# A change to a kernel

A Trainium2 kernel in raw Bass. Each change is traced through the code before it is run; then its result is given, and at the end why.

## The inputs

From the reference program:

~~~python
D_MODEL = 1024
BATCH = 1
SEQ = 512
DEPTH = 1
DEC_BATCH = 8
DEC_SEQ = 4
PAST_LEN = 2048
PAGE_SIZE = 128
HEAD_DIM = 64
RWKV_HEADS = D_MODEL // (2 * HEAD_DIM)
C_A = RWKV_HEADS * HEAD_DIM
R_DECAY = 32
R_ICLR = 32
R_GATE = 96
RW_IN = 3 * C_A + R_DECAY + R_ICLR + R_GATE
NSA_HEADS = D_MODEL // (2 * HEAD_DIM)
NSA_KV_HEADS = 2
NSA_GROUP = NSA_HEADS // NSA_KV_HEADS
C_B = NSA_HEADS * HEAD_DIM
KV_W = 2 * NSA_KV_HEADS * HEAD_DIM
CMP_LEN = 32
CMP_STRIDE = 16
CMP_RATIO = CMP_LEN // CMP_STRIDE
CMP_HIDDEN = HEAD_DIM
SEL_BLOCK = 64
N_SEL = 16
WINDOW = 512
Q_BLOCK = 64
OFF_Q = RW_IN
OFF_KVC = OFF_Q + C_B
OFF_KVS = OFF_KVC + KV_W
OFF_KVW = OFF_KVS + KV_W
OFF_NG = OFF_KVW + KV_W
OFF_MG = OFF_NG + 3 * NSA_HEADS
N_IN = OFF_MG + 2 * D_MODEL
N_GROUPS = 4
EXPERTS_PER_GROUP = 8
N_EXPERTS = N_GROUPS * EXPERTS_PER_GROUP
TOP_K = 2
D_EXPERT = D_MODEL // 2
MOE_BLOCK = 128
RMS_EPS = 1e-6
GN_EPS = 64e-5
NEG_INF = -1e30
FORCE_SCORE = 1e6
F32 = jnp.float32
~~~

The reference program's inputs, by name, type and shape:

~~~text
x_prompt: float32 [1, 512, 1024]
x_sample: float32 [8, 4, 1024]
cache_cmp_kv: float32 [1, 160, 128, 2, 2, 64]
cache_slc_kv: float32 [1, 160, 128, 2, 2, 64]
cache_win_kv: float32 [1, 8, 512, 2, 2, 64]
state_wkv: float32 [1, 8, 8, 64, 64]
state_shift: float32 [1, 8, 1696]
page_table: int32 [8, 16]
norm1: float32 [1, 1024]
w_in: float32 [1, 1024, 5048]
mu_shift: float32 [1, 1696]
w0: float32 [1, 512]
w_decay_up: float32 [1, 32, 512]
a0: float32 [1, 512]
w_iclr_up: float32 [1, 32, 512]
w_gate_up: float32 [1, 96, 512]
k_k: float32 [1, 512]
k_a: float32 [1, 512]
r_k: float32 [1, 8, 64]
ln_x_w: float32 [1, 512]
ln_x_b: float32 [1, 512]
q_norm: float32 [1, 64]
kc_norm: float32 [1, 64]
ks_norm: float32 [1, 64]
kw_norm: float32 [1, 64]
cmp_pe_k: float32 [1, 32, 64]
cmp_w1_k: float32 [1, 32, 64, 64]
cmp_b1_k: float32 [1, 64]
cmp_w2_k: float32 [1, 64, 64]
cmp_pe_v: float32 [1, 32, 64]
cmp_w1_v: float32 [1, 32, 64, 64]
cmp_b1_v: float32 [1, 64]
cmp_w2_v: float32 [1, 64, 64]
w_branch_a: float32 [1, 512, 1024]
w_branch_b: float32 [1, 512, 1024]
w_out: float32 [1, 1024, 1024]
norm2: float32 [1, 1024]
w_route_group: float32 [1, 1024, 4]
b_route_group: float32 [1, 4]
w_route_expert: float32 [1, 1024, 32]
b_route_expert: float32 [1, 32]
w_exp_gate: float32 [1, 32, 1024, 512]
w_exp_up: float32 [1, 32, 1024, 512]
w_exp_down: float32 [1, 32, 512, 1024]
~~~

## The kernel

This version passes the check below. Parts that the changes do not touch are left out, as marked.

~~~python
from contextlib import ExitStack
import concourse.bass as bass
from concourse import mybir
import numpy as np
F32 = mybir.dt.float32
F32R = mybir.dt.float32r
I32 = mybir.dt.int32
U32 = mybir.dt.uint32
ALU = mybir.AluOpType
ACT = mybir.ActivationFunctionType
AX_X = mybir.AxisListType.X
P = 128
D = 1024
KC = D // P
TPR, NB, TS = 512, 8, 4
TSM = NB * TS
T = TPR + TSM
TH = T // 2
HD = 64
RW_IN = 1696
CH = 64
NCH = TPR // CH + 1
TP = NCH * CH
LV = 5
PAGE, NPAGES, PAST = 128, 16, 2048
NKC_P = (TPR - 32) // 16 + 1
# ... lines 27 to 36 left out
JG = 6
NGATE = 2 * JG
LATE_CONSTS = ("ident", "ones", "before", "iota_e", "egroup", "iota_o", "slotval", "outside", "iota_c")
def shape_constants():
# ... lines 41 to 58 left out
    start = np.where(tok < TPR, tok % CH == 0, tok % TS == 0)
# ... lines 60 to 103 left out
class Chain:
    def __init__(self, eng, sem):
        self.eng, self.sem, self.n = eng, sem, 0
    def __call__(self, ins):
        self.n += 1
        ins.then_inc(self.sem, 1)
        self.eng.wait_ge(self.sem, self.n)
def in_halves(ps):
    return ps.rearrange("p (b n) -> p b n", b=2)[:, :, 0:TH]
def two(ap):
    return ap.rearrange("p (b n) -> p b n", b=2)
def project_inputs(nc, io, PS, sem, cst, z, scr):
    with ExitStack() as ctx:
        def t(name, shape, dt=F32):
            return ctx.enter_context(nc.sbuf_tensor(name, shape, dt))
# ... lines 119 to 167 left out
        with nc.Block() as block:
# ... lines 169 to 189 left out
            def _(pool):
                nc.gpsimd.memset(z[:, 12:14, :], 0.0).then_inc(zeroed, 1)
                n_st = [0] * NEV
                for k, (s, kind, i, rows, width) in enumerate(tok_units):
# ... lines 194 to 196 left out
                    if i == 4:
                        for j, (at, wd) in enumerate(quarters[kind]):
# ... lines 199 to 201 left out
                            elif kind == "kvcs":
                                pool.dma_start(io["kvc" if j < 2 else "kvs"][r, at % 256:at % 256 + wd], ev[q, e, 0:wd]
# ... lines 204 to 211 left out
                    elif kind == "kvcs":
                        pool.dma_start(io["kvc"][r, :], ev[0:rows, e, 0:256]).then_inc(stored[e], 16)
                        pool.dma_start(io["kvs"][r, :], ev[0:rows, e, 256:512]).then_inc(stored[e], 16)
# ... lines 215 to 229 left out
            def _(pe):
# ... lines 231 to 238 left out
                for i, (s, kind, a, m, b) in enumerate(units):
# ... lines 240 to 242 left out
                    if kind == "T":
                        if i >= 2:
                            pe.wait_ge(evac_act if i % 2 == 0 else evac_dve, i // 2)
                        for n in range(2):
                            for c in range(KC):
                                if i == 0 and n == 0:
                                    pe.wait_ge(h_ready, c + 1)
                                last = nc.tensor.matmul(out[:, n], w[:, s % NW, c, a:a + m], hT[:, c, n * TH:n * TH + TH],
                                                        start=(c == 0), stop=(c == KC - 1))
                    else:
# ... lines 253 to 255 left out
                        for c in range(KC):
                            if a == 4:
                                for j, (at, wd) in enumerate(quarters[kind]):
                                    last = nc.tensor.matmul(quarter_psum(i)[TSM * j:TSM * j + TSM, 0:wd], hT[:, c, TPR:T],
# ... lines 260 to 266 left out
                for n in range(2):
                    for c in range(KC):
                        last = nc.tensor.matmul(in_halves(PS[:, 3072:4096])[:, n], wgate[:, 0, c, :],
                                                hT[:, c, n * TH:n * TH + TH], start=(c == 0), stop=(c == KC - 1))
# ... lines 271 to 349 left out
def gate_rows(io, u, n=1):
    return io["y2_dram"].rearrange("r n -> (r n)").rearrange("(u p t) -> p u t", p=P, t=T)[:, u:u + n]
def rwkv(nc, io, PS, sem, cst, z, hold, table, scr):
    Pm = io["P"]
    with ExitStack() as ctx:
        def t(name, shape, dt=F32):
            return ctx.enter_context(nc.sbuf_tensor(name, shape, dt))
# ... lines 357 to 470 left out
        with nc.Block() as block:
            @block.sync
            def _(sp):
# ... lines 474 to 488 left out
                sp.dma_start(table[:], io["page_table"]).then_inc(cw_in, 16)
# ... lines 490 to 500 left out
                sp.dma_start(io["oa_dram"], BD[:, :, 0:T]).then_inc(out_dma, 16)
# ... lines 502 to 504 left out
            def shift_rows(eng, link, cs):
                n = cs.stop - cs.start
                link(eng.tensor_tensor(zm(cs)[:, :, 1:TPR], z[:, cs, 0:TPR - 1], z[:, cs, 1:TPR], ALU.subtract))
                link(eng.tensor_scalar(zm(cs)[:, :, 0:1], z[:, cs, 0:1], -1.0, None, ALU.mult))
                zs = z[:, cs, TPR:T].rearrange("p c (b t) -> p c b t", t=TS)
                zms = zm(cs)[:, :, TPR:T].rearrange("p c (b t) -> p c b t", t=TS)
                for c in range(n):
                    link(eng.tensor_tensor(zms[:, c, :, 1:TS], zs[:, c, :, 0:TS - 1], zs[:, c, :, 1:TS], ALU.subtract))
                link(eng.tensor_tensor(zms[:, :, :, 0], shift[:, cs], zs[:, :, :, 0], ALU.subtract))
            @block.gpsimd
            def _(pool):
# ... lines 516 to 529 left out
                for at, end, n in ((0, TPR, CH), (TPR, T, TS)):
# ... lines 531 to 536 left out
            def _(dve):
# ... lines 538 to 541 left out
                link(V.tensor_copy(lastz[:, :, 0:1], z[:, :, TPR - 1:TPR]))
                link(V.tensor_copy(lastz[:, :, 1:1 + NB], z[:, :, TPR + TS - 1:T:TS]))
# ... lines 544 to 699 left out
            def _(act):
# ... lines 701 to 731 left out
                A(wc[:, :, 0:8], L[:, :, CH - 1:TPR:CH], ACT.Exp)
                A(wc[:, :, 8:16], L[:, :, TPR + TS - 1:T:TS], ACT.Exp).then_inc(exps, 1)
# ... lines 734 to 772 left out
            def _(pe):
                M = nc.tensor.matmul
                def gates(u):
# ... lines 776 to 778 left out
                    for n in range(2):
                        for c in range(KC):
                            last = M(gate_ps(u)[:, n], wgate[:, u % 2, c, :], hT[:, c, n * TH:n * TH + TH],
# ... lines 782 to 824 left out
                def grams(c):
                    ts = slice(c * CH, (c + 1) * CH)
                    if c == NCH - 1:
                        pe.wait_ge(s0_in, 16)
                        pe.wait_ge(g1_out, c)
                        for pr in range(4):
                            for b in range(NB):
                                for h in halves:
                                    s4 = slice(TPR + TS * b, TPR + TS * b + TS)
# ... lines 834 to 969 left out
                        level_t(middle, 4)
                tk = tok[(NCH - 1) % 2]
                for pr in range(4):
                    pe.wait_ge(exp_out, pr + 1)
                    if pr >= 2:
                        pe.wait_ge(sf_out, pr - 1)
                    for h in halves:
                        o = 512 * (pr % 2)
                        M(PS[h, o:o + 512], tk[h, 1, pr], expd[pr % 2][h, 0], start=True, stop=False)
                        last = M(PS[h, o:o + 512], tk[h, 2, pr], expd[pr % 2][h, 1], start=False, stop=True)
                    last.then_inc(sf_mm, 1)
                pe.wait_ge(gn_ready, 1)
                pe.wait_ge(sf_out, 4)
                for pr in range(4):
                    for c in range(NCH):
                        for h in halves:
# ... lines 986 to 994 stand in the diff
                src = pool[bass.ds(page, 1)].rearrange("a p k t -> p (a k) t")
                eng.dma_start(dst(b, 4 * i + j), src).then_inc(arrived, 16)
def compress(nc, io, PS, sem, cst, hold, table, kcT_p, vc_p, kcT_s, vc_s):
    with ExitStack() as ctx:
        def t(name, shape, dt=F32):
            return ctx.enter_context(nc.sbuf_tensor(name, shape, dt))
        NRAW, NPAIR = 5, NB // 2
        w1, w2, pe2, gain = compress_weights(hold)
        rows = t("c_rows", [P, 4, 256])
        cols = t("c_cols", [P, 2, 32, NKC_P + 1])
        raw = t("c_raw", [P, NRAW, NPAGES, 2, PAGE])
        byl = t("c_byl", [P, 2, 2, 16, 2, P])
        bias = t("c_bias", [P, 1])
        hid0, hid = t("c_hidp", [P, 2, NKC_P]), [t(f"c_hid{h}", [P, 2, 2 * NKC_S]) for h in range(2)]
        kraw = t("c_kraw", [P, 2, 2, P])
        ksq = t("c_ksq", [P, 2, P])
# ... lines 1011 to 1013 left out
        arrived, arrived_pool = ([sem(f"c_arrived{q}{b}") for b in range(NB)] for q in ("", "_pool"))
# ... lines 1015 to 1019 left out
        half = (slice(0, HD), slice(HD, P))
# ... lines 1021 to 1031 left out
        def load_sequence(eng, b, first, count, landed):
            if b >= NRAW:
                eng.wait_ge(sorted_out, 2 * (b - NRAW + 1))
            n = count // 2
            with eng.Fori(0, 2) as i:
                pages = [eng.value_load(table[0:1, bass.ds(n * i + (b * NPAGES + first + j), 1)], min_val=0,
                                        max_val=io["cmp_pool"].shape[0] - 1) for j in range(n)]
                for j, page in enumerate(pages):
                    src = io["cmp_pool"][bass.ds(page, 1)].rearrange("a p k t -> p (a k) t")
                    dst = raw[:, b % NRAW, bass.ds(n * i + (first + j), 1)].rearrange("p a k t -> p (a k) t")
                    eng.dma_start(dst, src).then_inc(landed[b], 16)
        with nc.Block() as block:
            @block.sync
            def _(sp):
                sp.dma_start(rows[:], io["kvc"][0:TPR, :].rearrange("(i p) n -> p i n", p=P)).then_inc(rows_in, 16)
                for b in range(NB):
                    load_sequence(sp, b, 0, 6, arrived)
# ... lines 1049 to 1053 left out
            def _(pe):
# ... lines 1055 to 1062 left out
                def first(r):
# ... lines 1064 to 1067 left out
                    for l in range(32):
                        for g in range(2):
                            for kv in range(2):
                                if r == 0:
                                    rhs, out = cols[half[g], kv, l, :], hidden_ps(r, g)[half[kv], 0:NKC_P + 1]
                                else:
                                    o = l // 16
                                    rhs = byl[half[g], (r - 1) % 2, kv, l % 16, :, o:o + NKC_S]
                                    out = hidden_ps(r, g)[half[kv], 0:2 * NKC_S]
                                last = M(out, w1[half[g], kv, l, :], rhs, start=(l == 0), stop=(l == 31))
# ... lines 1078 to 1112 left out
            def _(act):
                A = nc.scalar.activation
                load_sequence(act, 0, 12, 4, arrived)
# ... lines 1116 to 1121 left out
                def hidden(r):
                    n = sequences(r) * length(r)
                    act.wait_ge(hid_mm, r + 1)
                    for g in range(2):
                        for kv in range(2):
                            A(hidden_of(r)[half[g], kv, 0:n], hidden_ps(r, g)[half[kv], 0:n], ACT.Silu,
                              bias=bias[half[kv], 0:1]).then_inc(hid_out, 1)
# ... lines 1129 to 1132 left out
                load_sequence(act, 1, 12, 4, arrived)
# ... lines 1134 to 1136 left out
                for b in range(2, 5):
                    load_sequence(act, b, 12, 4, arrived)
                load_sequence(act, 5, 12, 4, arrived)
                hidden(1)
                root(1)
                load_sequence(act, 6, 12, 4, arrived)
                load_sequence(act, 7, 12, 4, arrived)
# ... lines 1144 to 1147 left out
            def _(dve):
# ... lines 1149 to 1151 left out
                def by_position(b):
                    q = b // 2
                    dve.wait_ge(arrived[b], 16 * 10)
# ... lines 1155 to 1199 left out
                for kv, name in enumerate(("b1k", "b1v")):
                    link(V.tensor_tensor(bias[half[kv], 0:1], hidden_ps(0, 0)[half[kv], NKC_P:NKC_P + 1], io["P"](name)[half[kv]],
# ... lines 1202 to 1215 left out
def prompt_attention(nc, io, PS, sem, cst, kcT_p, vc_p, table, kv, wkv):
    with ExitStack() as ctx:
        def t(name, shape, dt=F32):
            return ctx.enter_context(nc.sbuf_tensor(name, shape, dt))
# ... lines 1220 to 1223 left out
        qT = t("a_qT", [P, 4, TPR])
        kT = t("a_kT", [P, 2, TPR])
        E = t("a_E", [P, 3, 2, TPR])
# ... lines 1227 to 1231 left out
        obT = t("a_obT", [P, 4, TPR])
        half = (slice(0, HD), slice(HD, P))
# ... lines 1234 to 1242 left out
        pv_mm, o_mm, o_out = sem("a_pv_mm"), sem("a_o_mm"), sem("a_o_out")
# ... lines 1244 to 1253 left out
        with nc.Block() as block:
            @block.sync
            def _(sp):
# ... lines 1257 to 1260 left out
                for br, src in enumerate((io["kvs"], io["kvw"])):
                    rr = src[0:TPR, :].rearrange("(i p) n -> p i n", p=P)
                    sp.dma_start(krow[:, br], rr[:, :, 0:P]).then_inc(k_in, 16)
                sp.dma_start(gate[:], io["gate_dram"][0:TPR, :].rearrange("(i p) (b h) -> p i b h", p=P, b=3)).then_inc(v_in, 16)
                for br, src in enumerate((io["kvs"], io["kvw"])):
                    rr = src[0:TPR, :].rearrange("(i p) n -> p i n", p=P)
                    sp.dma_start(vrow[:, br], rr[:, :, P:256]).then_inc(v_in, 16)
                for b in range(4):
                    sp.dma_start(wkv[:, b], io["win_kv"][b]).then_inc(ahead, 16)
                load_pages(sp, table, lambda b, i: kv[:, b, bass.ds(i, 1)].rearrange("p a k t -> p (a k) t"),
                           io["slc_pool"], 0, ahead)
                sp.dma_start(io["win_s"][:, 0:508], io["win_cache"][:, TS:512]).then_inc(stored, 16)
                sp.dma_start(io["win_s"][:, 508:512], io["kvw"][TPR:T, :].rearrange("(b t) n -> b t n", b=NB)
                             ).then_inc(stored, 16)
                sp.wait_ge(o_out, 4)
                for g in range(2):
                    for a in range(2):
                        sp.dma_start(io["ob_dram"][half[a], 2 * g:2 * g + 2, 0:TPR], obT[half[g], a:4:2, :]
                                     ).then_inc(stored, 16)
                sp.wait_ge(stored, 96)
                sp.wait_ge(ahead, 16 * (4 + 4 * NPAGES))
            @block.tensor
            def _(pe):
# ... lines 1284 to 1296 left out
                for m in range(4):
                    for i in range(4):
                        for g in range(2):
                            o = NKC_P * (4 * i + m)
                            last = M(psC[:, g, o:o + NKC_P], qT[half[g], m, i * P:i * P + P], kcT_p[half[g], g, :],
                                     start=True, stop=True)
                last.then_inc(c_mm, 1)
                def scores(k):
# ... lines 1305 to 1308 left out
                    for g in range(2):
                        last = M(psS(k)[:, g, 0:n], qT[half[g], m, i * P:i * P + P], kT[half[g], br, 0:n],
# ... lines 1311 to 1330 left out
                def values(i, br):
                    for g in range(2):
                        pe.wait_ge(turn_out[g], 8 * i + 4 * br + 4)
                    if br == 0:
# ... lines 1335 to 1337 left out
                        for g in range(2):
                            M(psO(i)[half[g]], vc_p[0:NKC_P, half[g]], pcT[0:NKC_P, i, g].rearrange("p m q -> p (m q)"),
                              start=True, stop=False)
                    for j in range(i + 1):
                        for g in range(2):
                            last = M(psO(i)[half[g]], vrow[:, br, j, half[g]],
                                     pT_of(i, br, g)[:, j].rearrange("p m q -> p (m q)"),
                                     start=False, stop=(br == 1 and j == i))
                    last.then_inc(pv_mm if br == 0 else o_mm, 1)
# ... lines 1347 to 1356 left out
            def _(dve):
# ... lines 1358 to 1402 left out
                def turned(k):
                    i, br, m = units[k]
                    dve.wait_ge(turn_mm[1], k + 1)
                    if k >= 8:
                        dve.wait_ge((pv_mm, o_mm)[br], i)
# ... lines 1408 to 1429 left out
            def _(act):
# ... lines 1431 to 1449 left out
                def turned(k):
                    i, br, m = units[k]
                    act.wait_ge(turn_mm[0], k + 1)
                    if k >= 8:
                        act.wait_ge((pv_mm, o_mm)[br], i)
# ... lines 1455 to 1459 left out
                def output(i):
                    act.wait_ge(o_mm, i + 1)
# ... lines 1462 to 1472 left out
def sample_tiles(nc, ctx):
    def t(name, shape, dt=F32):
        return ctx.enter_context(nc.sbuf_tensor(name, shape, dt))
    return dict(kv=t("s_kv", [P, 4, NPAGES, 2, PAGE]), qrow=t("s_qrow", [TSM, 512]), nrow=t("s_nrow", [TSM, 2, 256]),
# ... lines 1477 to 1481 left out
def attend_and_merge(nc, block, io, PS, sem, cst, kcT_s, vc_s, table, kv_first, wkv, sa, wk, x1, first, big, second, xe,
                     slots, toks, late, w_in, routed):
    with ExitStack() as ctx:
        def t(name, shape, dt=F32, c=ctx):
            return c.enter_context(nc.sbuf_tensor(name, shape, dt))
        hT, oT, mT = (big[:, KC * T * i:KC * T * (i + 1)] for i in range(3))
        hT, mT = (a.rearrange("p (c t) -> p c t", c=KC) for a in (hT, mT))
        oT = oT.rearrange("p (k c t) -> p k c t", k=2, c=4)
# ... lines 1490 to 1492 left out
        gv = first[0][:, 0:NGB * 2 * TH].rearrange("p (b k t) -> p b k t", b=NGB, k=2)
        gv_in, wl_in = [sem(f"m_gv_in{b}") for b in range(NGB)], sem("m_wl_in")
        NWB = 3
        wb = xe[:, 0:8 * NWB * P].rearrange("p (j k c n) -> p j k c n", j=NWB, k=2, c=4)
        sg = t("m_sg", [P, 2, 2, TH])
# ... lines 1498 to 1513 left out
        h_in, o_in, small_in = sem("m_h_in"), [sem("m_o_in0"), sem("m_o_in1")], sem("m_small_in")
        wb_in = [[sem(f"m_wb_in{b}_{k}") for k in range(2)] for b in range(NWB)]
        wo_in = sem("m_wo_in")
        gates_mm, sig_out, merged = sem("m_gates_mm"), sem("m_sig_out"), sem("m_merged")
        out_mm, x1_ready, xn_ready = sem("m_out_mm"), sem("m_x1_ready"), sem("m_xn_ready")
        sq_out, root_in, root_out, rstd_ready = sem("m_sq_out"), sem("m_root_in"), sem("m_root_out"), sem("m_rstd_ready")
        turn_mm, turn_out, wr_ready = sem("m_turn_mm"), sem("m_turn_out"), sem("m_wr_ready")
        h2_ready, h2_stored, first_stored = sem("m_h2_ready"), routed["h2_stored"], routed["first_stored"]
        lg_mm, lg_out = sem("m_lg_mm"), sem("m_lg_out")
        oh_ready, rank_mm, hot_ready, table_mm = sem("m_oh_ready"), sem("m_rank_mm"), sem("m_hot_ready"), sem("m_table_mm")
        xe_zeroed = sem("m_xe_zeroed")
        toks_ready = routed["toks_ready"]
        dchain = sem("m_dchain")
        rows = [min(P, T - i * P) for i in range(5)]
        order = (4, 0, 1, 2, 3)
        kvs = (kv_first, sa["kv"])
        late_win = kv_first[:, 3].rearrange("p c k n -> p (c k n)").rearrange("p (b c n) -> p b c n", b=4, c=8)
        qrow, nrow, gate, Q, nT, gr, g3, Es, Ew, Ec, mx, sm, pT, nTp, pcT, imp0, imp, top, ot, o64, obT = (
            sa[k] for k in ("qrow", "nrow", "gate", "Q", "nT", "gr", "g3", "Es", "Ew", "Ec", "mx", "sm", "pT", "nTp", "pcT",
                            "imp0", "imp", "top", "ot", "o64", "obT"))
# ... lines 1534 to 1547 stand in the diff
        turns = ([5, 5, 5, 5, 2], [4, 4, 4, 4, 4, 2])
# ... lines 1549 to 1554 stand in the diff
            base = 1024 * (u % 2) if u < NEARLY else 2048 * (u % 2) + 1024
            return PS[:, base:base + 1024].rearrange("p (k t) -> p k t", k=2)[:, :, 0:TH]
        def gate_ps(u):
            return PS[:, 2048 * (u % 2):2048 * (u % 2) + 1024].rearrange("p (k t) -> p k t", k=2)[:, :, 0:TH]
        def turn_at(hf, rnd):
            return 1024 * (rnd % 2) if hf == 0 else 2048 + 512 * (rnd % 2)
        def load_branch(eng, v):
            j = units[v][1] if v < NEARLY else JG + v - NEARLY
            if v >= NWB:
                eng.wait_ge(gates_mm, v - NWB + 1)
            for k in range(2):
                eng.dma_start(wb[:, v % NWB, k], io["w_branch"][k, j]).then_inc(wb_in[v % NWB][k], 16)
            if v < NEARLY:
                n = units[v][0]
                if v >= NGB:
                    eng.wait_ge(merged, v - NGB + 1)
                eng.dma_start(gv[:, v % NGB], gate_rows(io, 2 * j, 2)[:, :, n * TH:n * TH + TH]).then_inc(gv_in[v % NGB], 16)
        def logits_ps(p):
            return PS[0:rows[order[p]], 3072 + 512 * (p % 2):3072 + 512 * (p % 2) + 36]
        osm, osm_out = sg[0:TSM].rearrange("p a b n -> p (a b n)")[:, 0:D], sem("m_osm_out")
        @block.sync
        def _(sp):
            sp.dma_start(qrow[:], io["q_dram"][TPR:T, :]).then_inc(rows_in, 16)
# ... lines 1578 to 1594 stand in the diff
            sp.wait_ge(merged, NEARLY)
            for m in range(3):
                sp.dma_start(first[m][:], expert_matrix(io, m, 0)).then_inc(w_in[0][m], 16)
            sp.wait_ge(gates_mm, 2 * KC)
            for m in range(2):
                sp.dma_start(X[m], expert_matrix(io, m, 1)).then_inc(w_in[1][m], 16)
            for p in range(4):
                i = order[p]
                sp.wait_ge(h2_ready, p + 1)
                sp.dma_start(io["h2_dram"][i * P:i * P + rows[i], :], h2[0:rows[i], p]
                             ).then_inc(h2_stored if p else first_stored, 16)
            sp.wait_ge(out_mm, 9)
# ... lines 1607 to 1615 stand in the diff
            for i in range(5):
                pool.dma_start(x1[0:rows[i], i, :], io["x"][i * P:i * P + rows[i], :]).then_inc(small_in, 16)
            pool.wait_ge(gates_mm, 2 * KC)
            nc.gpsimd.memset(xe[0:CAP, :], 0.0).then_inc(xe_zeroed, 1)
            pool.wait_ge(xe_zeroed, 1)
        @block.tensor
        def _(pe):
            M, X = nc.tensor.matmul, nc.tensor.transpose
            def unit(u):
                n, j = units[u]
# ... lines 1626 to 1631 stand in the diff
                    pe.wait_ge(merged, NEARLY)
                elif u >= 2:
                    pe.wait_ge(merged, u - 1)
                for k in range(2):
                    if j >= JG:
                        for c in range(KC):
                            M(gate_ps(u)[:, k], wg[:, j - JG, k, c, :], hT[:, c, ns], start=(c == 0), stop=(c == KC - 1))
                    pe.wait_ge(wb_in[v % NWB][k], 16 * (v // NWB + 1))
                    if u == 0:
                        pe.wait_ge(o_in[k], 16)
                    for c in range(4):
                        last = M(product_ps(u)[:, k], wb[:, v % NWB, k, c, :], oT[:, k, c, ns], start=(c == 0), stop=(c == 3))
                last.then_inc(gates_mm, 1)
            def tiles(hf):
                return [(b, slice(32 * b, 32 * b + 32), Q[:, 4 * hf + b, :]) for b in range(4)]
            def small(hf):
# ... lines 1648 to 1654 left out
                last.then_inc(small_mm, 1)
            def window_scores(hf):
                for b, r, q in tiles(hf):
                    last = M(PS[r, WINB[hf]:WINB[hf] + 512], q, late_win[:, b, 0:8:2] if hf else wkv[:, b, :, 0, :], start=True, stop=True)
                last.then_inc(win_mm, 1)
# ... lines 1660 to 1686 left out
            def values(hf):
                kv = kvs[hf]
# ... lines 1689 to 1693 left out
                for c in range(4):
                    for b, r, q in tiles(hf):
                        M(PS[r, OB + P:OB + 2 * P], pT[:, 16 + c, r], late_win[:, b, 2 * c + 1] if hf else wkv[:, b, c, 1],
# ... lines 1697 to 1701 left out
                last.then_inc(o_mm, 1)
# ... lines 1703 to 1709 left out
            for br in range(2):
                last = X(PS[:, 128 + 32 * br:160 + 32 * br], nrow[:, br, 0:P], id32)
            last.then_inc(prep_mm, 1)
            pe.wait_ge(prep_out, 1)
            small(0)
            window_scores(0)
            for c in range(4):
                for b, r, q in tiles(0):
                    last = M(PS[r, 512 * c:512 * c + 512], q, kvs[0][:, b, 4 * c:4 * c + 4, 0, :], start=True, stop=True)
            last.then_inc(sel_mm, 1)
            turn_cmp(0)
            importance(0)
            turn_rows(0)
            values(0)
            turn_back(0)
            pe.wait_ge(small_used, 1)
# ... lines 1726 to 1747 stand in the diff
            turn_rows(1)
            values(1)
            unit(5)
            turn_back(1)
            for u in range(JG, 2 * KC):
                unit(u)
            pe.wait_ge(merged, 2 * KC)
            pe.wait_ge(wo_in, 32)
            pe.wait_ge(wr_ready, 1)
            def project_samples():
                for c in range(KC):
                    for j in range(4):
                        last = M(PS[TSM * j:TSM * j + TSM, 3584:3840], mT[:, c, TPR:T],
                                 wo[j // 2][:, c, 256 * (j % 2):256 * (j % 2) + 256], start=(c == 0), stop=(c == KC - 1))
                last.then_inc(out_mm, 1)
            def project(i, hf, cs):
# ... lines 1764 to 1797 left out
            def table(p):
# ... lines 1799 to 1812 left out
            for q in (2, 3, 4):
# ... lines 1814 to 1818 left out
                if q == 2:
                    table(0)
                project(i, 0, range(4, 8))
                project(i, 1, range(0, 4))
                rank(q - 1)
                project(i, 1, range(4, 6))
                turn(q, 0)
                project(i, 1, range(6, 8))
                table(q - 1)
            turn(4, 1)
            logits(4)
            rank(4)
            table(4)
        @block.scalar
        def _(act):
            A = nc.scalar.activation
            def cmp_exp(hf):
                act.wait_ge(cexp_in, hf + 1)
                A(Ec[:, 0:NKC_S], Ec[:, 0:NKC_S], ACT.Exp, bias=mx[:, 0:1], scale=0.125,
                  accum_out=sm[:, 0:1]).then_inc(cexp_out, 1)
            def row_exp(hf):
# ... lines 1840 to 1856 stand in the diff
                A(Es[:, 512 * c:512 * c + 512], PS[:, at:at + 512], ACT.Copy).then_inc(score_out, 1)
            row_exp(1)
            for u in range(NEARLY, 2 * KC):
                n = u % 2
                act.wait_ge(gates_mm, u + 1)
                if u >= NEARLY + 2:
                    act.wait_ge(merged, u - 1)
                A(sg[:, n], gate_ps(u), ACT.Sigmoid).then_inc(sig_out, 1)
            act.wait_ge(out_mm, 1)
            for j in range(4):
                A(osm[:, 256 * j:256 * j + 256], PS[TSM * j:TSM * j + TSM, 3584:3840], ACT.Copy).then_inc(osm_out, 1)
            def turned(p, h):
                r = rows[order[p]]
                act.wait_ge(turn_mm, 2 * p + h + 1)
                if p >= 2:
                    act.wait_ge(lg_mm, p - 1)
# ... lines 1873 to 1908 left out
        def _(dve):
            link = Chain(dve, dchain)
            V = nc.vector
            def merge_unit(u):
                n, j = units[u]
                if u < NEARLY:
                    dve.wait_ge(gv_in[u % NGB], 16 * (u // NGB + 1))
                    dve.wait_ge(gates_mm, u + 1)
                    g = gv[:, u % NGB]
                else:
                    dve.wait_ge(sig_out, u - NEARLY + 1)
                    g = sg[:, u % 2]
                link(V.tensor_tensor(g, g, product_ps(u), ALU.mult))
                V.tensor_tensor(mT[:, j, n * TH:n * TH + TH], g[:, 0], g[:, 1], ALU.add).then_inc(merged, 1)
            def cmp_rows(hf):
                dve.wait_ge(small_mm, hf + 1)
                link(V.tensor_tensor(gr[:], PS[:, GATEC[hf]:GATEC[hf] + 24], cst["rowhead"], ALU.mult))
                link(V.reduce_sum(g3[:], gr[:].rearrange("p (b h) -> p b h", b=3), AX_X))
                link(V.tensor_copy(Ec[:, 0:NKC_S], PS[:, CMPC[hf]:CMPC[hf] + NKC_S]))
                link(V.reduce_max(mx[:, 0:1], Ec[:, 0:NKC_S], AX_X))
                link(V.tensor_scalar(mx[:, 0:1], mx[:, 0:1], -0.125, None, ALU.mult))
                dve.sem_inc(cexp_in, 1)
            def window_rows(hf):
                new = cst["new_s"][:, hf * TSM:hf * TSM + TSM]
                dve.wait_ge(win_mm, hf + 1)
# ... lines 1934 to 1941 stand in the diff
                link(V.reciprocal(sm[:, 0:1], sm[:, 0:1]))
                link(V.tensor_scalar(Ec[:, 0:NKC_S], Ec[:, 0:NKC_S], sm[:, 0:1], None, ALU.mult))
                dve.sem_inc(pc_ready, 1)
                dve.wait_ge(pc_mm, hf + 1)
                link(V.tensor_copy(pcT[0:NKC_S, :], PS[0:NKC_S, PCC[hf]:PCC[hf] + P]))
                dve.sem_inc(pc_out, 1)
            def blocks_chosen(hf):
                dve.wait_ge(imp_mm, 2 * hf + 1)
                link(V.tensor_copy(imp0[:], PS[:, IMPC[hf]:IMPC[hf] + NSB]))
                dve.sem_inc(imp_out, 1)
                dve.wait_ge(imp_mm, 2 * hf + 2)
                link(V.tensor_copy(imp[:], PS[:, SUMC[hf]:SUMC[hf] + NSB]))
                link(V.memset(imp[:, 0:1], 1e6))
                link(V.memset(imp[:, NSB - 2:NSB], 1e6))
                for _ in range(2):
                    link(V.max(top[:], imp[:]))
                    link(V.match_replace(imp[:], top[:], imp[:], -1.0))
                link(V.tensor_scalar(imp[:], imp[:], -1.0, NEG, ALU.not_equal, ALU.mult))
                dve.sem_inc(imp_out, 1)
            def score_rows(hf):
                new = cst["new_s"][:, hf * TSM:hf * TSM + TSM]
                if hf:
                    dve.wait_ge(score_out, 4)
                else:
                    dve.wait_ge(sel_mm, 1)
# ... lines 1967 to 1970 left out
                dve.sem_inc(small_used, 1)
# ... lines 1972 to 1987 left out
            def gated_rows(hf):
                dve.wait_ge(o_mm, hf + 1)
# ... lines 1990 to 1997 left out
            def rows_back(hf):
                dve.wait_ge(back_mm, hf + 1)
                src = PS[0:HD, BACK[hf]:BACK[hf] + P].rearrange("p (b c a t) -> p a c b t", b=4, c=4, a=2)
                for par in range(2):
                    for c in range(4):
                        dst = obT[64 * par:64 * par + 64, c, 16 * hf:16 * hf + 16].rearrange("p (b t) -> p b t", t=TS)
                        link(V.tensor_copy(dst, src[:, par, c]))
                dve.sem_inc(back_out, 1)
            link(V.memset(Q[:], 0.0))
            dve.wait_ge(prep_mm, 1)
            for hh in range(8):
                g, par = hh // 4, hh % 2
                src = PS[64 * par:64 * par + 64, 32 * (hh // 2):32 * (hh // 2) + 32]
                link(V.tensor_copy(Q[64 * g:64 * g + 64, :, g * 16 + hh % 4 * 4:g * 16 + hh % 4 * 4 + 4],
                                   src.rearrange("p (b t) -> p b t", t=TS)))
            link(V.tensor_copy(nT[:], PS[:, 128:192].rearrange("p (k t) -> p k t", k=2)))
            dve.sem_inc(prep_out, 1)
            cmp_rows(0)
            window_rows(0)
            cmp_weights(0)
            blocks_chosen(0)
            score_rows(0)
            rows_turned(0)
# ... lines 2021 to 2031 stand in the diff
            merge_unit(4)
            rows_turned(1)
            gated_rows(1)
            rows_back(1)
            link(V.tensor_copy(oT[:, 1, :, TPR:T], obT[:]))
            dve.sem_inc(samples_in, 1)
            merge_unit(5)
            for u in range(JG, 2 * KC):
                merge_unit(u)
                if u == JG:
                    dve.wait_ge(small_in, 16 * 8)
                    link(V.memset(ss[:], 1.0))
                    link(V.memset(sq[:], 1.0))
                    link(V.memset(gl[:], NEG))
                    link(V.memset(lg[:], 0.0))
                    link(V.memset(cum[:, 0], 0.0))
                    V.tensor_tensor(wr[:], wr[:], io["P"]("norm2", 0, KC).unsqueeze(2).to_broadcast([P, KC, 36]),
                                    ALU.mult).then_inc(wr_ready, 1)
            def samples():
                dve.wait_ge(osm_out, 4)
                V.tensor_tensor(x1[0:TSM, 4, :], x1[0:TSM, 4, :], osm[:], ALU.add).then_inc(x1_ready, 1)
                dve.wait_ge(x1_ready, 1)
                V.tensor_tensor(h2[0:TSM, 0], x1[0:TSM, 4, :], n2[0:TSM, :], ALU.mult).then_inc(xn_ready, 2)
            def half(p, hf):
                i = order[p]
                n = 2 * i + hf
                dve.wait_ge(out_mm, n + 2)
                cols = slice(512 * hf, 512 * hf + 512)
                xs = x1[:, i, cols]
# ... lines 2061 to 2113 left out
            half(1, 0)
            choose(0)
            half(1, 1)
            place(0)
            for q in (2, 3, 4):
                stats(q - 1)
                choose(q - 1)
                half(q, 0)
                place(q - 1)
                half(q, 1)
# ... lines 2124 to 2138 left out
def expert_matrix(io, m, e):
    src = io[("w_exp_gate", "w_exp_up", "w_exp_down")[m]]
    return src[bass.ds(e, 1)].rearrange("a (p c) n -> p (a c n)", p=P)
def experts(nc, block, io, PS, sem, cst, wk, x1, first, big, second, xe_all, slots, toks, ids, late, w_in, routed):
    with ExitStack() as ctx:
        def t(name, shape, dt=F32):
            return ctx.enter_context(nc.sbuf_tensor(name, shape, dt))
# ... lines 2146 to 2194 left out
        def each_overflow(eng, body):
            eng.wait_ge(tables, 1)
            over = eng.value_load(ids[0:1, NBLK:NBLK + 1], min_val=0, max_val=NOV)
            with eng.If(over > 0):
                with eng.Fori(0, NOV) as j:
                    with eng.If(j < over):
# ... lines 2201 to 2203 left out
        def _(sp):
# ... lines 2205 to 2213 left out
            def overflow(j):
                e = sp.value_load(ids[0:1, bass.ds(j + NE, 1)], min_val=0, max_val=NE - 1)
# ... lines 2216 to 2228 left out
        def _(pool):
            def gather(b, rows):
                pool.indirect_dma_start(xe[:, b, :], None, io["h2_dram"], bass.IndirectOffsetOnAxis(ap=rows, axis=0),
                                        bounds_check=T - 1, oob_is_err=False).then_inc(x_in[b], 16)
            def scatter(b, rows):
                pool.indirect_dma_start(io["y2_dram"], bass.IndirectOffsetOnAxis(ap=rows, axis=0), ye[:, b, :], None,
# ... lines 2235 to 2255 left out
            def overflow(j):
                nc.gpsimd.tensor_copy(gi[:], toks[:, bass.ds(j + NE, 1)]).then_inc(idx_ready, 1)
                nc.gpsimd.tensor_copy(si[:], slots[:, bass.ds(j + NE, 1)]).then_inc(idx_ready, 1)
# ... lines 2259 to 2461 left out
def tail(nc, io, PS, sem, cst, kcT_s, vc_s, table, kv, wkv, sa, wk, x1, first, big, second, xe, slots, toks, ids, late):
    w_in = [[sem(f"w_in{s}_{m}") for m in range(3)] for s in range(3)]
    routed = {k: sem("t_" + k) for k in ("toks_ready", "h2_stored", "first_stored")}
    with nc.Block() as block:
        attend_and_merge(nc, block, io, PS, sem, cst, kcT_s, vc_s, table, kv, wkv, sa, wk, x1, first, big, second, xe,
                         slots, toks, late, w_in, routed)
        experts(nc, block, io, PS, sem, cst, wk, x1, first, big, second, xe, slots, toks, ids, late, w_in, routed)
def build(nc, io):
    with ExitStack() as ctx:
        def stage(run, *args):
            own = []
            def sem(name):
                own.append(nc.alloc_semaphore(name))
                return own[-1]
# ... lines 2476 to 2480 left out
        par = ctx.enter_context(nc.sbuf_tensor("par", [P, NPAR], F32))
# ... lines 2482 to 2490 left out
        with ExitStack() as c2:
            hold = c2.enter_context(nc.sbuf_tensor("hold", [P, 8 * TP], F32))
            table = c2.enter_context(nc.sbuf_tensor("table", [1, NB * NPAGES], I32))
            with nc.sbuf_tensor("scr", [P, 7680], F32) as scr, nc.sbuf_tensor("z", [P, 14, TP], F32) as z:
                stage(project_inputs, cst, z, scr)
                stage(rwkv, cst, z, hold, table, scr)
# ... lines 2497 to 2500 left out
            stage(compress, cst, hold, table, kcT_p, vc_p, kcT_s, vc_s)
            kv = c2.enter_context(nc.sbuf_tensor("kv", [P, 4, NPAGES, 2, PAGE], F32))
            wkv = hold[:, 0:4096].rearrange("p (b c k n) -> p b c k n", b=4, c=4, k=2)
            stage(prompt_attention, cst, kcT_p, vc_p, table, kv, wkv)
# ... lines 2505 to 2507 left out
        big = ctx.enter_context(nc.sbuf_tensor("big", [P, 3 * KC * T], F32))
        first = [ctx.enter_context(nc.sbuf_tensor(f"first{m}", [P, 2 * HW], F32)) for m in range(3)]
# ... lines 2510 to 2514 left out
        stage(tail, cst, kcT_s, vc_s, table, kv, wkv, sa, wk, x1, first, big, second, xe, slots, toks, ids, late)
# ... lines 2516 to 2531 left out
def kernel(**inputs):
# ... lines 2533 to 2537 left out
    arrays, io = {}, {}
# ... lines 2539 to 2541 left out
        io[name] = nc.dram_tensor("in_" + name, a.shape, mybir.dt.from_np(a.dtype), kind="ExternalInput").ap()
    def take(name, shape):
        io[name] = nc.dram_tensor("out_" + name, shape, F32, kind="ExternalOutput").ap()
    def scratch(name, shape, dt=F32):
        io[name] = nc.dram_tensor("scratch_" + name, shape, dt, kind="Internal").ap()
    tokens = np.concatenate([w["x_prompt"].reshape(TPR, D), w["x_sample"].reshape(TSM, D)], 0)
# ... lines 2548 to 2564 left out
    take("kvs", (T, 256))
# ... lines 2566 to 2574 left out
    scratch("oa_dram", (P, 4, T))
    scratch("h_dram", (P, KC, T))
    scratch("ob_dram", (P, 4, T))
# ... lines 2578 to 2586 left out
    give("slc_pool", np.stack([pool_s[:, :, 0].transpose(0, 2, 1), pool_s[:, :, 1]], 2))
    win = w["cache_win_kv"].reshape(NB, 4, P, 2, P)
    give("win_kv", np.stack([win[:, :, :, 0].transpose(0, 3, 1, 2), win[:, :, :, 1].transpose(0, 2, 1, 3)], 3))
# ... lines 2590 to 2604 left out
    def rows(a):
        return a[0:TPR].reshape(1, 1, TPR, 2, 2, HD), a[TPR:].reshape(1, NB, TS, 2, 2, HD)
    (cp, cs), (sp, ss), (wp, ws) = rows(o["kvc"]), rows(o["kvs"]), rows(o["kvw"])
# ... lines 2608 to 2611 left out
    return (o["y"][0:TPR].reshape(1, TPR, D), o["y"][TPR:].reshape(NB, TS, D), cp, sp, wp, wkv_p, sh[None, 0:1],
            cs, ss, o["win_s"].reshape(1, NB, 512, 2, 2, HD), wkv_s, sh[None, 1:])
~~~

## The check

Each version is built for the chip and then run in the instruction-level simulator with its race detector on. The run must end, and the outputs must be finite and agree with the reference within bounds. A version can fail by a data race, a semaphore race, a deadlock, NaN or inf, wrong values, a read of memory that it has not written, or a refusal by the build. The simulator fills memory that was never written with NaN and refuses most reads of bytes that still belong to an earlier tile.

## Change 1, to the kernel above

~~~diff
--- before.py
+++ after.py
@@ -986,9 +986,9 @@
                             o = pr * 1024 + c * CH
                             last = M(PS[h, o:o + CH], Yt[h, c, pr], cst["eye2"][h, :], start=True, stop=True)
                     last.then_inc(back_mm, 1)
-def load_pages(eng, table, dst, pool, half, arrived, seqs=range(4)):
+def load_pages(eng, table, dst, pool, half, arrived, seqs=range(4), groups=(0, NPAGES // 4)):
     for b in seqs:
-        with eng.Fori(0, NPAGES // 4) as i:
+        with eng.Fori(*groups) as i:
             pages = [eng.value_load(table[0:1, bass.ds(4 * i + ((4 * half + b) * NPAGES + j), 1)], min_val=0,
                                     max_val=pool.shape[0] - 1) for j in range(4)]
             for j, page in enumerate(pages):
@@ -1534,14 +1534,13 @@
         rows_in, pages, win_in = sem("s_rows_in"), sem("s_pages"), sem("s_win_in")
         pages_pool = sem("s_pages_pool")
         prep_mm, prep_out = sem("s_prep_mm"), sem("s_prep_out")
-        small_mm, small_used, sel_mm, win_mm, win_used = (sem("s_small_mm"), sem("s_small_used"), sem("s_sel_mm"),
-                                                          sem("s_win_mm"), sem("s_win_used"))
+        small_mm, small_used, sel_mm, win_mm = sem("s_small_mm"), sem("s_small_used"), sem("s_sel_mm"), sem("s_win_mm")
         score_mm, score_out = sem("s_score_mm"), sem("s_score_out")
         cexp_in, cexp_out, pc_ready = sem("s_cexp_in"), sem("s_cexp_out"), sem("s_pc_ready")
         pc_mm, pc_out, imp_mm, imp_out = sem("s_pc_mm"), sem("s_pc_out"), sem("s_imp_mm"), sem("s_imp_out")
         e_in, e_out, turn1_mm, turn1_out = sem("s_e_in"), sem("s_e_out"), sem("s_turn_mm"), sem("s_turn_out")
         o_mm, o_out, back_mm, back_out = sem("s_o_mm"), sem("s_o_out"), sem("s_back_mm"), sem("s_back_out")
-        samples_in = sem("s_samples_in")
+        samples_in, o_rest, pages_act = sem("s_samples_in"), sem("s_o_rest"), sem("s_pages_act")
         NEWC, WNEWC, CMPC = (2048, 3200), (2048 + 64, 3232), (2048 + 128, 3072)
         WINB, MISC, OB = (2560, 2048), 3072, 3584
         GATEC, PCC, IMPC, SUMC, BACK = (3072, 3264), (3072, 3328), (3200, 3456), (3264, 3504), (3328, 3968)
@@ -1549,6 +1548,8 @@
         rounds_before = (0, 5)
         units = [(n, j) for n in range(2) for j in range(JG)] + [(n, j) for j in range(JG, KC) for n in range(2)]
         NEARLY = 2 * JG
+        def page_at(b, i):
+            return kvs[1][:, b, bass.ds(i, 1)].rearrange("p a k t -> p (a k) t")
         def load_of(u):
             return u if u < NEARLY else NEARLY + (u - NEARLY) // 2
         def product_ps(u):
@@ -1578,17 +1579,25 @@
             sp.dma_start(nrow[:, 0], io["kvs"][TPR:T, :]).then_inc(rows_in, 16)
             sp.dma_start(nrow[:, 1], io["kvw"][TPR:T, :]).then_inc(rows_in, 16)
             sp.dma_start(gate[:], io["gate_dram"][TPR:T, :]).then_inc(rows_in, 16)
-            load_pages(sp, table, lambda b, i: kvs[1][:, b, bass.ds(i, 1)].rearrange("p a k t -> p (a k) t"),
-                       io["slc_pool"], 1, pages, (0, 1))
+            load_pages(sp, table, page_at, io["slc_pool"], 1, pages, (0,))
+            load_pages(sp, table, page_at, io["slc_pool"], 1, pages, (3,), (0, 2))
+            sp.wait_ge(o_mm, 1)
+            for b in range(4):
+                sp.dma_start(late_win[:, b].rearrange("p (c k) n -> p c k n", k=2), io["win_kv"][4 + b]).then_inc(win_in, 16)
+            for v in range(1, NWB):
+                load_branch(sp, v)
+            sp.dma_start(oT[:, 0, :, TH:T], io["oa_dram"][:, :, TH:T]).then_inc(o_rest, 16)
+            sp.dma_start(oT[:, 1, :, TH:TPR], io["ob_dram"][:, :, TH:TPR]).then_inc(o_rest, 16)
             for v in range(NWB, 8):
                 load_branch(sp, v)
+            load_branch(sp, 8)
             sp.wait_ge(o_mm, 2)
             sp.dma_start(hT, io["h_dram"]).then_inc(h_in, 16)
             for a in range(2):
-                load_branch(sp, 8 + a)
+                load_branch(sp, 9 + a)
                 for k in range(2):
                     sp.dma_start(wg[:, a, k], io["w_gates"][k, JG + a]).then_inc(wl_in, 16)
-            for v in range(10, NEARLY + 2):
+            for v in range(11, NEARLY + 2):
                 load_branch(sp, v)
             for hf in range(2):
                 sp.dma_start(wo[hf], io["w_out"][hf]).then_inc(wo_in, 16)
@@ -1607,9 +1616,9 @@
             sp.dma_start(X[2], expert_matrix(io, 2, 1)).then_inc(w_in[1][2], 16)
         @block.gpsimd
         def _(pool):
-            load_pages(pool, table, lambda b, i: kvs[1][:, b, bass.ds(i, 1)].rearrange("p a k t -> p (a k) t"),
-                       io["slc_pool"], 1, pages_pool, (2, 3))
-            pool.wait_ge(samples_in, 1)
+            load_pages(pool, table, page_at, io["slc_pool"], 1, pages_pool, (2,))
+            load_pages(pool, table, page_at, io["slc_pool"], 1, pages_pool, (3,), (2, 4))
+            pool.wait_ge(gates_mm, NEARLY - 1)
             pool.dma_start(wr[:], io["w_route"]).then_inc(small_in, 16)
             pool.dma_start(n2[:], io["norm2_rows"]).then_inc(small_in, 16)
             pool.dma_start(br[:], io["b_route"]).then_inc(small_in, 16)
@@ -1626,6 +1635,7 @@
                 v, ns = load_of(u), slice(n * TH, n * TH + TH)
                 if u == JG:
                     pe.wait_ge(samples_in, 1)
+                    pe.wait_ge(o_rest, 32)
                 if u == NEARLY:
                     pe.wait_ge(h_in, 16)
                     pe.wait_ge(wl_in, 32 * (KC - JG))
@@ -1726,22 +1736,22 @@
             pe.wait_ge(back_out, 1)
             small(1)
             unit(0)
-            pe.wait_ge(win_in, 64)
-            window_scores(1)
             turn_cmp(1)
-            unit(1)
             importance(1)
-            pe.wait_ge(pages, 16 * 2 * NPAGES)
-            pe.wait_ge(pages_pool, 16 * 2 * NPAGES)
+            pe.wait_ge(pages, 16 * 24)
+            pe.wait_ge(pages_pool, 16 * 24)
+            pe.wait_ge(pages_act, 16 * NPAGES)
             for c in range(4):
-                if c == 1:
-                    pe.wait_ge(win_used, 1)
                 if c >= 2:
                     pe.wait_ge(score_out, c - 1)
                 at = 2560 - 512 * (c % 2)
                 for b, r, q in tiles(1):
                     last = M(PS[r, at:at + 512], q, kvs[1][:, b, 4 * c:4 * c + 4, 0, :], start=True, stop=True)
                 last.then_inc(score_mm, 1)
+            unit(1)
+            pe.wait_ge(win_in, 64)
+            pe.wait_ge(score_out, 4)
+            window_scores(1)
             unit(2)
             unit(3)
             unit(4)
@@ -1840,17 +1850,16 @@
                 act.wait_ge(e_in, hf + 1)
                 A(Es[:], Es[:], ACT.Exp, bias=mx[:, 1:2], scale=0.125, accum_out=sm[:, 1:2])
                 A(Ew[:], Ew[:], ACT.Exp, bias=mx[:, 2:3], scale=0.125, accum_out=sm[:, 2:3]).then_inc(e_out, 1)
+            load_pages(act, table, page_at, io["slc_pool"], 1, pages_act, (1,), (0, 1))
             cmp_exp(0)
+            load_pages(act, table, page_at, io["slc_pool"], 1, pages_act, (1,), (1, 2))
             row_exp(0)
+            load_pages(act, table, page_at, io["slc_pool"], 1, pages_act, (1,), (2, 4))
             act.wait_ge(o_mm, 1)
-            for b in range(4):
-                act.dma_start(late_win[:, b].rearrange("p (c k) n -> p c k n", k=2), io["win_kv"][4 + b]).then_inc(win_in, 16)
-            act.dma_start(oT[:, 0], io["oa_dram"]).then_inc(o_in[0], 16)
-            act.dma_start(oT[:, 1, :, 0:TPR], io["ob_dram"][:, :, 0:TPR]).then_inc(o_in[1], 16)
+            act.dma_start(oT[:, 0, :, 0:TH], io["oa_dram"][:, :, 0:TH]).then_inc(o_in[0], 16)
+            act.dma_start(oT[:, 1, :, 0:TH], io["ob_dram"][:, :, 0:TH]).then_inc(o_in[1], 16)
             load_branch(act, 0)
             cmp_exp(1)
-            for v in range(1, NWB):
-                load_branch(act, v)
             for c in range(4):
                 act.wait_ge(score_mm, c + 1)
                 at = 2560 - 512 * (c % 2)
@@ -1934,8 +1943,6 @@
                 link(V.tensor_tensor(Ew[:, 0:TS], PS[:, WINB[hf]:WINB[hf] + TS], cst["win_old"], ALU.add))
                 link(V.tensor_copy(Ew[:, TS:512], PS[:, WINB[hf] + TS:WINB[hf] + 512]))
                 link(V.tensor_tensor(Ew[:, 512:512 + TSM], PS[:, WNEWC[hf]:WNEWC[hf] + TSM], new, ALU.add))
-                if hf:
-                    dve.sem_inc(win_used, 1)
                 link(V.reduce_max(mx[:, 2:3], Ew[:], AX_X))
             def cmp_weights(hf):
                 dve.wait_ge(cexp_out, hf + 1)
@@ -2021,11 +2028,11 @@
             gated_rows(0)
             rows_back(0)
             cmp_rows(1)
+            cmp_weights(1)
+            blocks_chosen(1)
             merge_unit(0)
+            merge_unit(1)
             window_rows(1)
-            cmp_weights(1)
-            merge_unit(1)
-            blocks_chosen(1)
             score_rows(1)
             merge_unit(2)
             merge_unit(3)
~~~

### Trace

1. The diff, hunk by hunk.
- `load_pages` gains `groups=(0, NPAGES // 4)`, passed to `eng.Fori(*groups)`.
- Semaphore `win_used` goes. `o_rest` and `pages_act` arrive.
- A helper `page_at` names the destination in `kvs[1]`.
- Sync queue: pages of sequence 0 and half of sequence 3, then a wait on `o_mm` 1, `late_win`, branches 1 and 2, and the second token half of `oT`. Branch 8 moves before the `o_mm` 2 wait, and the later branches shift by one.
- GpSimd queue: sequence 2, half of sequence 3, and a wait that changes from `samples_in` 1 to `gates_mm, NEARLY - 1`.
- Tensor: `unit(6)` gains a wait on `o_rest` 32. `window_scores(1)` moves behind the selected scores and `unit(1)`.
- Scalar: pages of sequence 1 in three parts. `oT` loads shrink to `0:TH`, and `late_win` and branches 1 and 2 leave.
- Vector: the `win_used` increment goes. `cmp_weights(1)` and `blocks_chosen(1)` move before `merge_unit(0)`.

2. Page counts. NPAGES is 16, so the default is `Fori(0, 4)`, as before. Sync loads 16 pages of sequence 0, then groups 0 and 1 of sequence 3 (8 pages), which is 24. GpSimd loads 16 + 8 = 24. Scalar loads groups 0; 1; 2 and 3, which is 16. The waits are `16 * 24`, `16 * 24` and `16 * NPAGES`. They equal the full totals, so no partial count can satisfy them. For b=3 the table index runs from 7*16+0 through i=1, j=3 at 7*16+7 on sync, and from 7*16+8 to 7*16+15 on GpSimd. The destinations are disjoint, and all 64 pages are covered.

3. Is `late_win` overwritten too early? It lies in `kv_first[:, 3]`, which the hf=0 scores and `values(0)` read. The sync queue now has `sp.wait_ge(o_mm, 1)` before the four loads, and that increment sits on the last matmul of `values(0)`. The access is ordered. `window_scores(1)` waits `win_in` 64 = 4*16.

4. The halves of `oT`. T is 544 and TH is 272. Units 0 to 5 have n=0 and read columns 0:272. These come from the scalar queue under `o_in[k]` 16. Units 6 to 11 have n=1 and read 272:544. Two loads fill `TH:T` for k=0 and `TH:TPR` for k=1, totalling 32 on `o_rest`. Vector writes k=1 columns 512:544 before `samples_in`. `unit(6)` waits on both, so every byte has its writer before its reader.

5. PSUM bank 4 without `win_used`. Scores use 2560 (c=0, 2) and 2048 (c=1, 3), which are banks 5 and 4. c=2 waits `score_out` 1 and c=3 waits 2. `window_scores(1)` writes 2048 only after `pe.wait_ge(score_out, 4)`, so the last scalar read of bank 4 has finished. Earlier use of bank 4 by hf=0 (NEWC, WNEWC, CMPC) was read before vector passed `rows_back(0)`, and tensor waits `back_out` 1. Units 0 and 1 use banks 0 to 3. No bank conflict appears here.

6. Order between tensor and vector around the move. Vector runs `cmp_rows(1)`, `cmp_weights(1)`, `blocks_chosen(1)`, `merge_unit(0)`, `merge_unit(1)`, `window_rows(1)`. Tensor runs `small(1)`, `unit(0)`, `turn_cmp(1)`, `importance(1)`, scores, `unit(1)`, `window_scores(1)`. `cmp_weights(1)` needs `cexp_out` 2, which scalar gives after `load_branch(act, 0)`, and that call has no slot wait at v=0. `merge_unit(1)` needs `gates_mm` 2, from `unit(1)`. Its scores need only `score_out` from scalar. That part moves forward without a cycle.

7. Branch loads. v=8 waits `gates_mm` 6, given by `unit(5)`, which tensor issues after `values(1)`. So the following `o_mm` 2 is already met. v=9 waits 7, v=10 waits 8, v=11 waits 9, v=12 waits 10. Slot v % 3 was last used by unit v-3 each time. `unit(6)` needs branch 6, issued at `gates_mm` 4. NGB is on a left-out line, so the exact `merged` thresholds are not computed.

8. The GpSimd wait: who gives `gates_mm` 11, and who needs what follows? JG is 6 and NEARLY is 12, so the line asks for 11. `unit(u)` increments `gates_mm` once, so 11 means that `unit(10)` has finished. Behind this wait stand three loads (`wr`, `n2`, `br`) and five `x1` loads, each `.then_inc(small_in, 16)`, together 128.

9. The reader of `small_in` is in the vector loop, which the diff leaves alone: `for u in range(JG, 2 * KC): merge_unit(u)`, then `if u == JG: dve.wait_ge(small_in, 16 * 8)`. So after `merge_unit(6)` vector stops with `merged` at 7 until all eight GpSimd loads land.

10. How far can tensor go with `merged` at 7? The line is `elif u >= 2: pe.wait_ge(merged, u - 1)`.
- `unit(7)` needs 6: passes, `gates_mm` 8.
- `unit(8)` needs 7: passes, `gates_mm` 9.
- `unit(9)` needs 8: only `merge_unit(7)` gives it, and vector is held before that.
`gates_mm` therefore stays at 9, and the GpSimd wait for 11 never ends. The circle is GpSimd on tensor (`gates_mm` 11), tensor on vector (`merged` 8), vector on GpSimd (`small_in` 128).

11. Could another party break it? The printed increments of `small_in` before the vector wait are exactly these eight, which match 16 * 8. No shown line on another queue adds to it. With the old wait, `samples_in` 1 was given by vector before `merge_unit(5)`, so GpSimd could load while vector waited. The replaced wait is later than the consumer. DMA latency and issue order do not matter, because the GpSimd sequencer never issues the loads.

12. Weighing. The page split, the `oT` halves, `late_win` and the bank 4 reuse are ordered by counts seen above, and no earlier fault emerged. The circle in step 10 does not depend on a schedule: every run reaches it once `merge_unit(6)` is done. The forecast is that the kernel stops there, with GpSimd, tensor and vector each waiting on another.

Verdict before the run: it deadlocks (chance of passing: 2 in 100).

### Result

The version deadlocked.

~~~text
DeadlockException: Deadlock detected!
simulate(): machine quiescent with 13 timeline(s) still parked — deadlock:
  Core 0: PL waits for PE, PE waits for DVE, DVE waits for PL.
  The program has branches, so an instruction said to be still to come may never run.
  Core 0: PL is stuck at I-10018 (DMACopy, kernel.py:1622): m_gates_mm (Sem127) is 9 and must be >= 11. PE I-10480 (Matmult, kernel.py:1653) would add 1, but comes 8 instructions after I-10471, where PE is stuck; 6 more instructions would add to it.
  Core 0: PE is stuck at I-10471 (EventSemaphore, just before kernel.py:1653): m_merged (Sem129) is 7 and must be >= 8. DVE I-11552 (TensorTensor, kernel.py:1931) would add 1, but comes 8 instruc
~~~

## Trying a fix

Step 10 found it. The message shows PL short of `m_gates_mm` 11 at 9, PE short of `m_merged` 8 at 7, and DVE waiting for PL, whose `small_in` detail is cut. With vector's `small_in` wait left where it is, the repair must ask for a count reached before `merge_unit(7)`, yet no earlier than `samples_in`; `JG + 1` is one.

~~~diff
--- before.py
+++ after.py
@@ -1619,5 +1619,5 @@
             load_pages(pool, table, page_at, io["slc_pool"], 1, pages_pool, (2,))
             load_pages(pool, table, page_at, io["slc_pool"], 1, pages_pool, (3,), (2, 4))
-            pool.wait_ge(gates_mm, NEARLY - 1)
+            pool.wait_ge(gates_mm, JG + 1)
             pool.dma_start(wr[:], io["w_route"]).then_inc(small_in, 16)
             pool.dma_start(n2[:], io["norm2_rows"]).then_inc(small_in, 16)
~~~

The seventh `gates_mm` increment comes from `unit(6)`, which needs only `merged` 5, so the eight loads start before vector's wait for `small_in` 128 can block tensor. `unit(6)` also waits for `samples_in` 1, so the loads stay behind the sample attention as before the change. Tensor alone increments `gates_mm`, in order, so the smaller count adds no semaphore race. The remaining risk is a second fault after unit 9, which the stopped run never reached. Chance of passing: 91 in 100.

The patched version passed the check.

It was not run on a chip. The patch cures the fault: `unit(6)` supplies the seventh `gates_mm` increment before vector needs the loads. The sentence that `unit(6)` "needs only `merged` 5" is too narrow: besides `samples_in` 1 it waits for `o_rest` 32 and for both parts of branch 6 in `wb_in`, which sync loads. None of these waits hangs on the held GpSimd loads, since the stopped run reached `gates_mm` 9 without them. It gives up part of the later start that `NEARLY - 1` asked for. Counts 8 and 9 would also come in time, and moving vector's `small_in` wait is another place to mend. No hunk was tested alone.

## Why change 1 failed

The rule comes from the code and the message: a wait must not stand ahead of work that its own increment depends on. In the passing kernel `samples_in` 1 kept it, since vector gives that before `merge_unit(5)` and so before it needs the loads. The debugging page of the Trainium skill lists an unsatisfiable set of semaphore waits among the usual causes of a hang, so a chip would hang too (not run).

The trace in hindsight. The forecast was right, and steps 8 to 11 decided it; their numbers recount correctly. Step 6 is false in "Its scores need only `score_out` from scalar": they also wait on `pages_act` for `16 * NPAGES`, or 256, which scalar's loads supply, and on `pages` and `pages_pool` for 384 each. That adds no cycle: no wait stands ahead of the page loads on sync and GpSimd, and only the hf=0 waits of `cmp_exp(0)` and `row_exp(0)` stand ahead of scalar's. Step 7 left the `merged` thresholds of `load_branch` open, since NGB is on a left-out line. The pass of the patched version, which keeps these loads, shows they do not deadlock there. That pass also keeps the reordering of steps 3 to 5 without an objection from the checker.

To carry over. When a wait in front of other work on a queue, such as a group of loads, is moved to a later count, find the consumer of that work and run the producer, step by step, up to the new count with that consumer stopped at its wait.
